# A change to a kernel

A Trainium2 kernel in raw Bass. Each change is traced through the code before it is run; then its result is given, and at the end why.

## The inputs

From the reference program:

~~~python
D_MODEL = 1024
BATCH = 1
SEQ = 256
DEPTH = 2
HEAD_DIM = 64
ROPE_DIM = HEAD_DIM // 4
ROPE_THETA = 500000.0
NORM_EPS = 1e-6
NEG = -1e30
BAND_BLOCK = 128
MAX_POS_OFFSET = 4096
NSA_HEADS = D_MODEL // HEAD_DIM
NSA_KV_HEADS = 4
NSA_GROUP = NSA_HEADS // NSA_KV_HEADS
CMP_BLOCK = 32
CMP_STRIDE = 16
CMP_HIDDEN = 4 * HEAD_DIM
SEL_BLOCK = 64
SEL_TOPN = 8
FORCE_SCORE = 1e4
WIN = 512
NSA_Q_CHUNK = 64
NSA_IN = NSA_HEADS * HEAD_DIM + 6 * NSA_KV_HEADS * HEAD_DIM + 3 * NSA_HEADS
DIL_PATTERNS = ((128, 1), (512, 4), (2048, 16))
N_DIL = len(DIL_PATTERNS)
DIL_HEADS = D_MODEL // HEAD_DIM
DIL_IN = N_DIL * 3 * DIL_HEADS * HEAD_DIM
D_FF = ((8 * D_MODEL + 3 * 256 - 1) // (3 * 256)) * 256
N_NSA_LAYERS = (DEPTH + 1) // 2
N_DIL_LAYERS = DEPTH // 2
kernel_name = 'hybrid_nsa_dilated_swiglu_trunk'
_drawn_inputs = setup_inputs
def setup_inputs(seed: int = 0) -> dict:
    key = jax.random.key(seed)
    ks = jax.random.split(key, 20)
    f32 = jnp.float32
    def nrm(k, shape, fan_in):
        return jax.random.normal(k, shape, f32) * (fan_in ** -0.5)
    def gain(k, shape):
        return 1.0 + 0.02 * jax.random.normal(k, shape, f32)
    nA, nB = N_NSA_LAYERS, N_DIL_LAYERS
    x = jax.random.normal(ks[0], (BATCH, SEQ, D_MODEL), f32)
    positions = (jax.random.randint(ks[1], (BATCH, 1), 0, MAX_POS_OFFSET, jnp.int32)
                 + jnp.arange(SEQ, dtype=jnp.int32)[None, :])
    return {
        'x': x,
        'positions': positions,
        'norm_mix_pre': gain(ks[2], (DEPTH, D_MODEL)),
        'norm_mix_post': gain(ks[3], (DEPTH, D_MODEL)),
        'norm_ffn_pre': gain(ks[4], (DEPTH, D_MODEL)),
        'norm_ffn_post': gain(ks[5], (DEPTH, D_MODEL)),
        'ffn_w_gu': nrm(ks[6], (DEPTH, D_MODEL, 2 * D_FF), D_MODEL),
        'ffn_w_down': nrm(ks[7], (DEPTH, D_FF, D_MODEL), D_FF),
        'nsa_w_in': nrm(ks[8], (nA, D_MODEL, NSA_IN), D_MODEL),
        'nsa_cmp_pos': 0.1 * jax.random.normal(ks[9], (nA, CMP_BLOCK, HEAD_DIM), f32),
        'nsa_cmp_wk1': nrm(ks[10], (nA, CMP_BLOCK * HEAD_DIM, CMP_HIDDEN), CMP_BLOCK * HEAD_DIM),
        'nsa_cmp_wk2': nrm(ks[11], (nA, CMP_HIDDEN, HEAD_DIM), CMP_HIDDEN),
        'nsa_cmp_wv1': nrm(ks[12], (nA, CMP_BLOCK * HEAD_DIM, CMP_HIDDEN), CMP_BLOCK * HEAD_DIM),
        'nsa_cmp_wv2': nrm(ks[13], (nA, CMP_HIDDEN, HEAD_DIM), CMP_HIDDEN),
        'nsa_w_o': nrm(ks[14], (nA, NSA_HEADS * HEAD_DIM, D_MODEL), NSA_HEADS * HEAD_DIM),
        'dil_w_in': nrm(ks[15], (nB, D_MODEL, DIL_IN), D_MODEL),
        'dil_w_o': nrm(ks[16], (nB, DIL_HEADS * HEAD_DIM, D_MODEL), DIL_HEADS * HEAD_DIM),
    }
def setup_inputs(seed=0):
    import zlib
    import numpy as np
    out = dict(_drawn_inputs(seed))
    spreads = {}
    factors = {'norm_ffn_post': 3.511}
    for name, (base, spread) in spreads.items():
        noise = np.random.default_rng([zlib.crc32(name.encode()), seed]).standard_normal(out[name].shape)
        drawn = base * np.exp(spread * noise) if base else spread * noise
        out[name] = __import__('jax').numpy.asarray(drawn.astype(out[name].dtype))
    for name, factor in factors.items():
        out[name] = (out[name] * factor).astype(out[name].dtype)
    return out
~~~

## The kernel

This version passes the check below. Parts that the changes do not touch are left out, as marked.

~~~python
from contextlib import ExitStack
import numpy as np
import concourse.bass as bass
from concourse import mybir
ALU = mybir.AluOpType
ACT = mybir.ActivationFunctionType
AX = mybir.AxisListType.X
F32 = mybir.dt.float32
F32R = mybir.dt.float32r
BF16 = mybir.dt.bfloat16
I32 = mybir.dt.int32
P = 128
D = 1024
S = 256
MT = S // P
KT = D // P
DH = 64
H = D // DH
HK = 4
G = H // HK
FF = 2816
FJ = FF // 256
EPS = 1e-6
NEG = -1e30
SCALE = DH ** -0.5
ROT = DH // 4
THETA = 500000.0
# ... lines 28 to 34 stand in the diff
TWO_PI = 6.283185307179586
MAGIC = 12582912.0
INF = 3.0e38
RS_MAGIC, RS_A, RS_K = float(0x5F210000), 1.207094421068867, 1.3861413103946667
N_CMPKV, N_SEL, N_WIN, N_Q0, N_W1, N_Q1, N_NSAO = 0, 2, 4, 6, 8, 10, 12
N_FFN0 = 16
FFN_PIECES = 3 * FJ
N_DIL = N_FFN0 + FFN_PIECES
N_DILO = N_DIL + 36
N_FFN1 = N_DILO + 4
N_END = N_FFN1 + FFN_PIECES
DIL_G = 4
DIL_N = 384
QK, V01, V2 = "qk", "v01", "v2"
def dil_chunks(g):
    qk = [(QK, p) for p in range(3)]
    if g == 0:
        return qk + [(V01, 0), (V2, 0)]
    return [(V01, 0)] + [(V2, 0)] * (g == 2) + qk
class Tile:
    def __init__(self, e, g, chunk, kind, pat, m, qk_no):
        self.e, self.g, self.chunk, self.kind, self.pat, self.m, self.qk_no = e, g, chunk, kind, pat, m, qk_no
def dil_tiles():
    tiles, chunk, qk_no = [], 0, 0
    for g in range(DIL_G):
        kinds = dil_chunks(g)
        order = [(i, m) for i in range(len(kinds)) for m in range(MT)]
        if g == 0:
            order[1], order[2] = order[2], order[1]
        for i, m in order:
            kind, pat = kinds[i]
            tiles.append(Tile(len(tiles), g, chunk + i, kind, pat, m, qk_no if kind == QK else None))
            qk_no += kind == QK
        chunk += len(kinds)
    return tiles
TILES = dil_tiles()
LAST_E = len(TILES)
N_TURNS = sum(x.kind == QK for x in TILES)
def pair_start(g, t):
    slots = [2 * x.e for x in TILES if x.g == g + 1]
    return slots[0] + 2 + (3 if len(slots) == 8 else 4) * t
def pairs_at(s, phase):
    return [(g, t) for g in range(DIL_G - 1) for t in range(4) if pair_start(g, t) + phase == s]
def value_phase(g, t):
    return 3 if t < 3 and pair_start(g, 1) - pair_start(g, 0) == 3 else 4
def values_at(s):
    return [(g, t) for g in range(DIL_G - 1) for t in range(4) if pair_start(g, t) + value_phase(g, t) == s]
class Piece:
    def __init__(self, n0):
        self.n0 = n0
    def __add__(self, k):
        return Piece(self.n0 + k)
    @property
    def slot(self):
        return self.n0 % RING
    def loaded(self):
        return 16 * (self.n0 // RING + 1)
    @property
    def woven(self):
        if N_DIL <= self.n0 < N_DILO:
            return True
        for first in (N_FFN0, N_FFN1):
            k = self.n0 - first
            if 0 <= k < FFN_PIECES - 1:
                return k < 2 or (k - 2) % 3 < 2
        return False
    @property
    def split_no(self):
        return self.n0 - 2 if self.n0 >= N_Q1 else self.n0
    def halves(self, k):
        return 2 * self.split_no + k
def view(t, off, dims, p0=0, n=P):
    width = int(np.prod(t.shape[1:]))
    return bass.AP(t, p0 * width + off, [[width, n]] + [list(d) for d in dims])
def build(nc, x, positions, norm_mix_pre, norm_mix_post, norm_ffn_pre, norm_ffn_post, ffn_w_gu,
          ffn_w_down, nsa_w_in, nsa_cmp_pos, nsa_cmp_wk1, nsa_cmp_wk2, nsa_cmp_wv1, nsa_cmp_wv2,
          nsa_w_o, dil_w_in, dil_w_o, out):
    ctx = ExitStack()
    with ctx:
        place = [(int(nc.sbuf_base) + 31) // 32 * 32]
        def sb(name, shape, dt=F32, at=None):
            size = int(np.prod(shape[1:])) * mybir.dt.size(dt)
            if at is None:
                at = place[0]
                place[0] = (at + size + 31) // 32 * 32
            assert at + size <= nc.sbuf_usable_end, name
            return nc.alloc_sbuf_tensor_at(name, shape, dt, offset=at)
        def zone(size):
            at = place[0]
            place[0] = at + size
            return at
        at_hi = place[0]
        w_hi = sb("w_hi", [P, RING, PIECE], F32R)
        w1_k = sb("w1_k", [P, RING, PIECE], at=at_hi)
        at_lo = zone(RING * PIECE * 4)
        w_lo = sb("w_lo", [P, RING, PIECE], F32R, at=at_lo)
        w_raw = sb("w_raw", [P, RING, PIECE], at=at_lo)
        h = sb("h", [P, MT, D])
        at_tmp = zone(MT * D * 4)
# ... lines 134 to 142 stand in the diff
        w2v = sb("w2v", [P, 2, DH], at=at_gp + 1024)
        hid_k = sb("hid_k", [P, 2, 64], at=at_gp + 1536)
        e_hid = sb("e_hid", [P, 256], at=at_gp + 2048)
        gates_t = sb("gates_t", [48, S], at=at_gp + 2048)
# ... lines 147 to 152 stand in the diff
        gw_raw = sb("gw_raw", [P, KT, P], at=at_a + 12288)
        qu_t = sb("qu_t", [P, H // 4, S], at=at_a + 8192)
        tb = sb("tb", [P, 16, 2, HK, 16], at=at_a + 12288)
        probs_b = sb("probs_b", [P, 4, 512], at=at_a + 12288)
        k_both = sb("k_both", [P, 2, HK, S], at=at_a + 20480)
        v_nsa = sb("v_nsa", [P, 2, MT, HK * DH], at=at_a + 28672)
        vc_bd = sb("vc_bd", [P, 2, 2 * G * DH], at=at_a + 32768)
        pc_t = sb("pc_t", [P, 2 * MT, P], at=at_a + 36864)
        junk_nsa = [sb("junk_nsa0", [P, D], at=at_a + 8192), sb("junk_nsa1", [P, D], at=at_a + 40960)]
        stage_nsa = sb("stage_nsa", [P, MT, 512], at=at_a + 40960)
        qk_t = sb("qk_t", [P, 4, 4, S], at=at_a)
        v0 = sb("v0", [P, 2, MT, 4 * DH], at=at_a + 16384)
        v12 = sb("v12", [P, 3, MT, 2, 4 * DH], at=at_a + 20480)
        ot_hi_s = sb("ot_hi_s", [P, 6, S], F32R, at=at_a + 32768)
        ot_lo_s = sb("ot_lo_s", [P, 6, S], F32R, at=at_a + 38912)
        silu = sb("silu", [P, MT, 256], at=at_a)
        hs = sb("hs", [P, MT, 256], at=at_a + 2048)
        junk = sb("junk", [P, 2, D], at=at_a + 4096)
        h_rows = nc.dram_tensor("h_rows", (S, D), F32, kind="Internal").ap()
        at_s = zone(10240)
        st_hi = sb("st_hi", [P, 512], F32R, at=at_s)
        st_lo = sb("st_lo", [P, 512], F32R, at=at_s + 2048)
        end_hi = sb("end_hi", [P, 512], F32R, at=at_s + 4096)
        end_lo = sb("end_lo", [P, 512], F32R, at=at_s + 6144)
        stage_rot = sb("stage_rot", [P, MT, 512], at=at_s)
        stage_dil = sb("stage_dil", [P, 2, 512], at=at_s)
        p_t2 = sb("p_t2", [P, 2, 512], at=at_s + 4096)
        mask_nsa = sb("mask_nsa", [P, 2 * P], BF16, at=at_s + 9216)
        mask_c = sb("mask_c", [P, MT, 16], at=at_s + 9728)
        valid_c = sb("valid_c", [P, MT, 16], at=at_s + 9856)
        cos2 = sb("cos2", [P, MT, ROT], at=at_s + 9984)
        sin2 = sb("sin2", [P, MT, ROT], at=at_s + 10112)
        at_m = zone(2048)
        mask_dil = sb("mask_dil", [P, MT, DIL_N], BF16, at=at_m)
        hid_v = sb("hid_v", [P, 2 * HK, G, 16], at=at_m)
        p_cmp = sb("p_cmp", [P, MT, H, 16], at=at_m)
        ident = sb("ident", [P, P + 1])
        bd_mask = sb("bd_mask", [P, 2 * G])
        g_t = sb("g_t", [P, 48])
        inv_f = sb("inv_f", [P, ROT // 2])
        kc_bd = sb("kc_bd", [P, HK, 32])
        gates = sb("gates", [P, MT, 48])
        rs = sb("rs", [P, 2 * MT])
        ssq = sb("ssq", [P, 3 * MT])
        nt = sb("nt", [P, 6, 2])
        rs_perm = sb("rs_perm", [P, MT])
        rs_v = sb("rs_v", [P, 2, 2, MT])
        of_class = sb("of_class", [P, 2])
        mn = sb("mn", [P, 8, 2])
        l_u = sb("l_u", [P, 8, 2])
        rl = sb("rl", [P, 8, 2])
        mx_c = sb("mx_c", [P, MT, H])
        l_c = sb("l_c", [P, MT, H])
        pos_i = sb("pos_i", [P, MT], I32, at=at_a + 8192)
        pos_f = sb("pos_f", [P, MT], at=at_a + 8256)
        ang = sb("ang", [P, MT, 8], at=at_a + 8320)
        turns = sb("turns", [P, MT, 8], at=at_a + 8448)
        half_pi = sb("half_pi", [P, MT, 8], at=at_a + 8576)
        rope_a = sb("rope_a", [P, 8, ROT], at=at_s + 8192)
        rope_b = sb("rope_b", [P, 8, ROT], at=at_s + 8704)
        ps = ctx.enter_context(nc.psum_tensor("ps", [P, 8, 512], F32))
        def bank(b, off=0, n=512):
            return ps[:, b, off:off + n]
        def xt_bank(b, m, half):
            return {0: 4 + 2 * m + half, 2: 4 + m + 2 * half}.get(b, 6 + half)
# ... lines 218 to 239 left out
        def ot_home(kt):
            return (ot_hi_s, ot_lo_s, kt) if kt < 6 else (xt_hi, xt_lo, kt)
        def dil_unit(i):
            return i // 2, i % 2
        def ot_dst(g, lo, c, n):
            t = ot_home(2 * g)
            pitch = t[lo].shape[-1]
            return view(t[lo], t[2] * pitch + c, [[pitch, 2], [1, n]])
        def ot_src(c, n):
            return view(ps, OT_BANK * 512 + c, [[S, 2], [1, n]])
# ... lines 250 to 278 left out
        proj_done = [sem(f"proj_done{i}") for i in range(2)]
# ... lines 280 to 310 left out
        def _(sp):
            def load(pc, *parts):
                for k, (src, c, dims) in enumerate(parts):
# ... lines 314 to 317 left out
            def chunk(n, w, c0, between=None):
                wv = w.rearrange("(k p) c -> p k c", p=P)
                for half in range(2):
                    if half and between:
                        between()
                    load(n + half, *[(wv[:, 4 * half + k:4 * half + k + 2, bass.ds(c0, 512)], 512 * k,
# ... lines 324 to 331 left out
            sp.dma_start(pos_i[:, :], bass.AP(positions.tensor, 0, [[1, P], [P, 2]]),
# ... lines 333 to 336 left out
            def cmp_w1(pc, half):
                sp.wait_ge(piece_used, pc.n0 - RING + 1)
                for k, (w, dst) in enumerate(((nsa_cmp_wk1, w1_k), (nsa_cmp_wv1, w_raw))):
# ... lines 340 to 350 left out
            def ffn_loads(n0, layer):
                gu = ffn_w_gu[layer].rearrange("(k p) (s c) -> p k s c", p=P, s=2)
                dn = ffn_w_down[layer].rearrange("(k p) c -> p k c", p=P)
                def gu_load(pc, j):
                    for half in range(2):
                        load(pc + half, *[(gu[:, 4 * half:4 * half + 4, s, bass.ds(j * 256, 256)], 256 * s,
                                           [[512, 4], [1, 256]]) for s in range(2)])
                def dn_load(pc, j):
                    load(pc, *[(dn[:, bass.ds(j * 2 + k, 1), :], D * k, [[D, 1], [1, D]]) for k in range(2)])
                def step(pc, j):
                    gu_load(pc, j)
                    dn_load(pc + 2, j - 1)
                gu_load(Piece(n0), 0)
                step(Piece(n0 + 2), 1)
                for it in range((FJ - 3) // 2):
                    for s in range(2):
                        step(Piece(n0 + 5 + 6 * it + 3 * s), it * 2 + (2 + s))
                step(Piece(n0 + 3 * FJ - 4), FJ - 1)
                dn_load(Piece(n0 + FFN_PIECES - 1), FJ - 1)
            out_proj(N_NSAO, nsa_w_o)
            ffn_loads(N_FFN0, 0)
            wv_dil = dil_w_in[0].rearrange("(k p) c -> p k c", p=P)
            def dil_chunk(n, cols):
                for half in range(2):
                    load(Piece(n + half), *[(wv_dil[:, 4 * half:4 * half + 4, c:c + 256], 256 * k,
                                             [[512, 4], [1, 256]]) for k, c in enumerate(cols)])
            n = N_DIL
            for g in range(DIL_G):
                for kind, pat in dil_chunks(g):
                    c = g * 4 * DH
                    dil_chunk(n, {QK: (3 * D * pat + c, 3 * D * pat + D + c),
                                  V01: (2 * D + c, 5 * D + c),
                                  V2: (8 * D + c, 8 * D + c + 4 * DH)}[kind])
                    n += 2
            out_proj(N_DILO, dil_w_o)
            ffn_loads(N_FFN1, 1)
            for q in range(2 * MT):
                m, half = q // 2, q % 2
                sp.wait_ge(h_ready[4][half], m + 1)
                sp.dma_start(out[0].rearrange("(p m) c -> m p c", m=MT)[m, :, half * 512:(half + 1) * 512],
                             h[:, m, half * 512:(half + 1) * 512]).then_inc(out_stored, 16)
            sp.wait_ge(out_stored, 16 * 2 * MT)
        @block.gpsimd
        def _(pool):
            done = [0]
            def link(ins):
                done[0] += 1
                ins.then_inc(pool_step, 1)
                pool.wait_ge(pool_step, done[0])
            link(pool.memset(ident[:, :], 0.0))
            pool.affine_select(out=ident[:, 0:P], in_=ident[:, 0:P], compare_op=ALU.not_equal, fill=1.0,
                               base=0, pattern=[[-1, P]], channel_multiplier=1).then_inc(ident_ready, 1)
            pool.memset(ident[0:1, P:P + 1], 1.0)
            pool.memset(gw_raw[:, :, 48:P], 0.0).then_inc(gate_zero, 1)
            for i in range(ROT // 2):
                f = float(np.float32(THETA) ** np.float32(-2.0 * i / ROT))
                ins = pool.memset(inv_f[:, i:i + 1], f)
            ins.then_inc(rope_ready, 1)
            link(pool.memset(mask_nsa[:, :], 0.0))
            pool.affine_select(out=mask_nsa[:, P:2 * P], in_=mask_nsa[:, P:2 * P], compare_op=ALU.is_ge,
                               fill=-NEG, base=0, pattern=[[-1, P]], channel_multiplier=1)\
                .then_inc(masks_ready, 1)
            for t, good, bad in ((mask_c, 0.0, NEG), (valid_c, 1.0, 0.0)):
                link(pool.memset(t[:, :, :], good))
                pool.affine_select(out=t[:, :, :], in_=t[:, :, :], compare_op=ALU.is_ge, fill=bad,
                                   base=-(CMP - 1), pattern=[[P, MT], [-STRIDE, 16]],
                                   channel_multiplier=1).then_inc(masks_ready, 1)
            link(pool.memset(kc_bd[:, :, :], 0.0))
            link(pool.memset(bd_mask[:, :], 1.0))
            link(pool.affine_select(out=bd_mask[:, :], in_=bd_mask[:, :], compare_op=ALU.is_ge, fill=0.0,
                                    base=0, pattern=[[-16, 2 * G]], channel_multiplier=1))
            pool.affine_select(out=bd_mask[:, :], in_=bd_mask[:, :], compare_op=ALU.is_ge, fill=0.0,
                               base=15, pattern=[[16, 2 * G]], channel_multiplier=-1).then_inc(masks_ready, 1)
# ... lines 424 to 430 stand in the diff
            pool.wait_ge(pct_psum, 2)
            link(pool.memset(mask_dil[:, :, :], 0.0))
            for cls in range(2):
                rows = slice(64 * cls, 64 * cls + 64)
                for m in range(MT):
                    p0 = mask_dil[rows, m, 0:256].rearrange("p (b q) -> p b q", b=2)
                    link(pool.affine_select(out=p0, in_=p0, compare_op=ALU.is_ge, fill=-NEG,
                                            base=m + 2 * cls, pattern=[[-1, 2], [-2, P]], channel_multiplier=4))
                    link(pool.affine_select(out=p0, in_=p0, compare_op=ALU.is_ge, fill=-NEG,
                                            base=128 - m - 2 * cls, pattern=[[1, 2], [2, P]], channel_multiplier=-4))
                p1 = mask_dil[rows, 0, 256 + cls:DIL_N:2]
                p2 = mask_dil[rows, 0, 257 - cls:DIL_N:2]
                link(pool.affine_select(out=p1, in_=p1, compare_op=ALU.is_ge, fill=-NEG,
                                        base=0, pattern=[[-1, 64]], channel_multiplier=1))
                link(pool.memset(p2, -NEG))
                for d in range(0, 64, 4):
                    link(pool.affine_select(out=p2, in_=p2, compare_op=ALU.not_equal, fill=0.0,
                                            base=cls - 1 - d, pattern=[[-1, 64]], channel_multiplier=1))
                    if cls == 0:
                        last = mask_dil[rows, 0, DIL_N - 1:DIL_N]
                        link(pool.affine_select(out=last, in_=last, compare_op=ALU.not_equal, fill=0.0,
                                                base=-d, pattern=[[-1, 1]], channel_multiplier=1))
            link(pool.tensor_copy(mask_dil[:, 1, 256:DIL_N], mask_dil[:, 0, 256:DIL_N]))
            pool.sem_inc(dilmask_ready, 1)
# ... lines 455 to 468 stand in the diff
                if isinstance(n, int):
                    n = Piece(n)
                if n.n0 >= N_END:
                    return
                for k in halves:
                    act.wait_ge(raw_loaded[n.slot][k], n.loaded())
                    if k == 0 and n.woven:
                        act.wait_ge(raw_loaded[n.slot][1], n.loaded())
                    c = 1024 * k
                    act.activation(w_hi[:, n.slot, c:c + 1024], w_raw[:, n.slot, c:c + 1024], ACT.Copy)\
                       .then_inc(hi_ready, 1)
            def xt_out(b, m, half, gain):
                act.wait_ge(xt_psum[b], 2 * m + half + 1)
                for k in range(4):
                    kt = 4 * half + k
                    src, dst = xt_views(b, m, half, kt, xd_hi if b == 2 else xt_hi)
                    ins = act.activation(dst, src, ACT.Copy, scale=g_t[:, 8 * gain + kt:8 * gain + kt + 1])
                ins.then_inc(xt_hi_ready[b], 1)
            squares = []
            def square(b, src, total, done, value):
                k = len(squares)
                if k >= 2:
                    act.wait_ge(*squares[k - 2])
                squares.append((done, value))
                dst = tmp[:, k % 2, :] if b == 0 else junk_nsa[k % 2][:, :] if b == 1 else junk[:, k % 2, :]
                act.activation(dst[:, 0:src.shape[-1]], src, ACT.Square,
                               accum_out=ssq[:, total:total + 1]).then_inc(done, 1)
            def h_squares(b, m):
                square(b, h[:, m, :], m, sq_h[b], m + 1)
            act.dma_start(rows[0][:, :], norm_mix_pre.rearrange("l (k p) -> (l k) p", p=P))\
               .then_inc(rows_loaded[0], 16)
            act.dma_start(rows[1][0:16, :], norm_ffn_pre.rearrange("l (k p) -> (l k) p", p=P))\
               .then_inc(rows_loaded[1], 16)
            act.dma_start(rows[1][16:32, :], nsa_cmp_pos[0].rearrange("(k a) d -> k (a d)", a=2))\
               .then_inc(rows_loaded[1], 16)
            act.wait_ge(ident_ready, 1)
            act.activation(rs[:, MT:MT + 1], ident[:, 0:1], ACT.Copy)
            act.wait_ge(gt_ready, 1)
            xt_out(0, 0, 0, 0)
            split(0)
            xt_out(0, 0, 1, 0)
            split(1)
            xt_out(0, 1, 0, 0)
            xt_out(0, 1, 1, 0)
            act.wait_ge(x_loaded[0], 16)
            h_squares(0, 0)
            act.wait_ge(x_loaded[1], 16)
            h_squares(0, 1)
            split(2)
            act.wait_ge(gw_loaded, 16)
            act.wait_ge(gate_zero, 1)
            act.activation(gw_hi[:, :, :], gw_raw[:, :, :], ACT.Copy).then_inc(gw_hi_ready, 1)
            ev = [0]
            def proj_evac(dsts):
                e = ev[0]
                m = e % 2
                if e < 2:
                    act.wait_ge(rs_ready[0], m + 1)
                act.wait_ge(proj_done[0], e + 1)
                for dst, src in dsts(m):
                    ins = act.activation(dst, src, ACT.Copy, scale=rs[:, m:m + 1])
                ins.then_inc(proj_out[0], 1)
                ev[0] += 1
            def twice(stage, m, c):
# ... lines 533 to 552 left out
            def pair_k(m, b):
                act.wait_ge(turned[0], m + 1)
                act.activation(view(pair, m * P, [[S, 4], [1, P]], n=64),
                               view(ps, b * 512, [[P, 4], [1, P]], n=64), ACT.Copy)
                lo = 1 if m == 0 else 0
                act.activation(view(pair, m * P - 1 + lo, [[S, 4], [1, P - lo]], p0=64, n=64),
                               view(ps, b * 512 + lo, [[P, 4], [1, P - lo]], p0=64, n=64), ACT.Copy)\
# ... lines 560 to 626 left out
            def ot_hi_nsa(g, j0=0, j1=4):
                r, cols = g // 2, slice(g % 2 * P, g % 2 * P + P)
                act.wait_ge(pv_done[0], g + 1 + (j0 > 0))
                act.activation(xt_hi[:, 4 * r + j0:4 * r + j1, cols], quads(OT_BANK)[:, j0:j1, :], ACT.Copy)\
# ... lines 631 to 694 left out
            def ffn(layer, n0):
                b = 1 + 2 * layer
                def silu_step(j, m):
                    act.wait_ge(gu_done[layer], ffn_order(j, m) + 1)
                    act.activation(silu[:, m, :], bank(gu_bank(j, m), 0, 256), ACT.Silu, scale=rs[:, m:m + 1])\
                       .then_inc(silu_done[layer], 1)
                def ht_out(j, m):
                    act.wait_ge(ht_psum[layer], ffn_order(j, m) + 1)
                    act.activation(view(st_of(j)[0], m * P, [[S, 2], [1, P]]),
                                   bank(6 + m, 0, 256).rearrange("p (a t) -> p a t", a=2), ACT.Copy)\
                       .then_inc(ht_hi[layer], 1)
# ... lines 706 to 715 left out
                gain = 2 + layer
# ... lines 717 to 747 left out
                if layer == 0:
# ... lines 749 to 770 left out
            def dil_evac(x):
                act.wait_ge(proj_done[1], x.e + 1)
# ... lines 773 to 791 left out
            def dil_turn_out(x):
# ... lines 793 to 795 left out
                at = qk_slot(x.g, x.pat) * 4 * S
                src = (2 + x.qk_no % 2) * 512
                for hp in range(2):
                    act.activation(view(qk_t, at + hp * S + 32 * x.m, [[P, 2], [64, 2], [1, 32]]),
                                   view(ps, src + P * hp, [[1, 2], [2, 2], [4, 32]]), ACT.Copy, scale=-SCALE)
                at, src = at + 2 * S, src + 2 * P
                if x.pat == 2 and x.m == 0:
                    act.activation(view(qk_t, at + P - 1, [[S, 2], [P, 2], [1, 1]]),
                                   view(ps, src, [[P, 2], [1, 2], [2, 1]]), ACT.Copy)
                    ins = act.activation(view(qk_t, at, [[S, 2], [P, 2], [1, 63]]),
                                         view(ps, src + 2, [[P, 2], [1, 2], [2, 63]]), ACT.Copy)
                else:
                    ins = act.activation(view(qk_t, at + x.m * 64 - (x.pat == 2), [[S, 2], [P, 2], [1, 64]]),
# ... lines 809 to 813 left out
            def dil_ot_hi(g, c=0, n=S):
# ... lines 815 to 843 left out
            for e in range(4, LAST_E):
# ... lines 845 to 897 left out
        def _(dve):
# ... lines 899 to 914 left out
            def rsqrt(totals, dst):
                v, hv, hk, y, t, y15 = (nt[:, i, 0:1] for i in range(6))
                if len(totals) == 1:
                    link(dve.tensor_scalar(v, totals[0], D * EPS, None, ALU.add))
                else:
                    link(dve.scalar_tensor_tensor(v, totals[0], D * EPS, totals[1], ALU.add, ALU.add))
# ... lines 921 to 925 left out
                dve.tensor_scalar(y15, y, 1.5 * RS_K * float(D) ** 0.5, None, ALU.mult)
# ... lines 927 to 929 left out
            def rsqrt_two(totals, of_h, dst):
                v, y, t, y15 = (nt[:, i, :] for i in range(4))
                dve.tensor_scalar(nt[:, 0, 1:2], of_h, D * EPS, None, ALU.add)
                link(dve.scalar_tensor_tensor(nt[:, 0, 0:1], totals[0], D * EPS, totals[1], ALU.add, ALU.add))
# ... lines 934 to 937 left out
                dve.tensor_scalar(y15, y, 1.5 * RS_K * float(D) ** 0.5, None, ALU.mult)
# ... lines 939 to 946 left out
            def xt_lo_out(b, m, half, gain):
                dve.wait_ge(xt_hi_ready[b], 2 * m + half + 1)
                for k in range(4):
                    kt = 4 * half + k
                    src, dst = xt_views(b, m, half, kt, xd_lo if b == 2 else xt_lo)
                    _, hi = xt_views(b, m, half, kt, xd_hi if b == 2 else xt_hi)
                    ins = dve.scalar_tensor_tensor(dst, src, g_t[:, 8 * gain + kt:8 * gain + kt + 1],
                                                   hi.bitcast(F32), ALU.mult, ALU.subtract)
# ... lines 955 to 1007 left out
            def pair_copy(m, b):
                t = view(ps, b * 512, [[P, 4], [1, P]], n=64)
                dve.tensor_copy(view(pair, HK * S + m * P, [[S, 4], [1, P]], n=64), t)
                lo = 1 if m == 0 else 0
                return dve.tensor_copy(
                    view(pair, HK * S + m * P - 1 + lo, [[S, 4], [1, P - lo]], p0=64, n=64),
                    view(ps, b * 512 + lo, [[P, 4], [1, P - lo]], p0=64, n=64))
            def blocks(kv):
                for k0 in (0, 8):
                    ins = dve.tensor_tensor(view(tb, k0 * 2 * 64 + kv * 64, [[2 * 64, 8], [16, HK], [1, NC]]),
                                            view(pair, kv * HK * S + 2 * k0, [[2, 8], [S, HK], [STRIDE, NC]]),
# ... lines 1019 to 1105 left out
                dve.tensor_scalar(p, p, rl[:, w % 4, 0:1], None, ALU.mult).then_inc(normed[1], 1)
            def ot_lo_nsa(g, j0=0, j1=4):
                r, cols = g // 2, slice(g % 2 * P, g % 2 * P + P)
                dve.wait_ge(ot_hi[0], g + 1 + (j0 > 0))
                dve.tensor_tensor(xt_lo[:, 4 * r + j0:4 * r + j1, cols],
                                  bank(OT_BANK).rearrange("p (a t) -> p a t", a=4)[:, j0:j1, :],
                                  xt_hi[:, 4 * r + j0:4 * r + j1, cols].bitcast(F32), ALU.subtract)\
                   .then_inc(ot_ready[0], 1)
            hid_silu()
            split(10)
            rope(0, 7, stage_rot, 0, 8, 0)
            hid_copies()
            split(11, (0,))
            dve.wait_ge(masks_ready, 4)
            mask_pair_nsa(0)
            vc_blocks()
            mask_pair_nsa(1)
            rope(0, 8, stage_rot, 1, 8, 1)
            norm_nsa(0)
            mask_pair_nsa(2)
            split(11, (1,))
            norm_nsa(1)
            mask_pair_nsa(3)
            cmp_scores(0)
            norm_nsa(2)
            mask_pair_nsa(4)
            norm_nsa(3)
            cmp_probs(0)
            mask_pair_nsa(5)
            norm_nsa(4)
            split(12, (0,))
            rope(0, 9, stage_rot, 0, 8, 0)
            mask_pair_nsa(6)
            ot_lo_nsa(0)
            norm_nsa(5)
            split(12, (1,))
            split(13, (0,))
            mask_pair_nsa(7)
            norm_nsa(6)
            split(13, (1,))
            mask_pair_nsa(8)
            split(14, (0,))
            rope(0, 10, stage_rot, 1, 8, 1)
            norm_nsa(7)
            mask_pair_nsa(9)
            split(14, (1,))
            norm_nsa(8)
            ot_lo_nsa(1)
            mask_pair_nsa(10)
            norm_nsa(9)
            mask_pair_nsa(11)
            split(15, (0,))
            cmp_scores(1)
            norm_nsa(10)
            mask_pair_nsa(12)
            cmp_probs(1)
            norm_nsa(11)
            mask_pair_nsa(13)
            split(15, (1,))
            norm_nsa(12)
            ot_lo_nsa(2)
            mask_pair_nsa(14)
            split(16, (0,))
            norm_nsa(13)
            mask_pair_nsa(15)
# ... lines 1171 to 1181 stand in the diff
                sums = [ssq[:, total:total + 1], ssq[:, total + 1:total + 2]]
                if next_h is None:
                    link(rsqrt(sums, rs[:, MT + m:MT + m + 1]))
                else:
                    dve.wait_ge(sq_h[next_h], 1)
                    rsqrt_two(sums, ssq[:, 0:1], view(rs, 2 * MT - 1, [[1 - 2 * MT, 2]]))\
                        .then_inc(rs_ready[next_h], 1)
                    dve.wait_ge(rs_ready[next_h], 1)
                dve.scalar_tensor_tensor(h[:, m, 0:512], tmp[:, m, 0:512], rs[:, MT + m:MT + m + 1],
                                         h[:, m, 0:512], ALU.mult, ALU.add).then_inc(h_ready[b][0], 1)
# ... lines 1192 to 1198 stand in the diff
                def hs_step(j, m):
                    dve.wait_ge(silu_done[layer], ffn_order(j, m) + 1)
                    dve.scalar_tensor_tensor(hs[:, m, :], bank(gu_bank(j, m), 256, 256), rs[:, m:m + 1],
                                             silu[:, m, :], ALU.mult, ALU.mult).then_inc(hs_ready[layer], 1)
                def ht_out(j, m):
                    dve.wait_ge(ht_hi[layer], ffn_order(j, m) + 1)
                    hi = view(st_of(j)[0], m * P, [[S, 2], [1, P]])
                    dve.tensor_tensor(view(st_of(j)[1], m * P, [[S, 2], [1, P]]),
                                      bank(6 + m, 0, 256).rearrange("p (a t) -> p a t", a=2),
                                      hi.bitcast(F32), ALU.subtract).then_inc(ht_ready[layer], 1)
                def step(j, nx):
                    split(nx)
                    split(nx + 1, (0,))
                    hs_step(j, 0)
                    split(nx + 1, (1,))
                    split(nx + 2, (0,))
                    ht_out(j - 1, 1)
                    ht_out(j, 0)
                    split(nx + 2, (1,))
                    hs_step(j, 1)
                b, gain = 1 + 2 * layer, 2 + layer
                hs_step(0, 0)
                xt_lo_out(b, 1, 0, gain)
                xt_lo_out(b, 1, 1, gain)
                ht_out(0, 0)
                hs_step(1, 0)
                split(Piece(n0 + 4))
                h_rs(b, 1)
                split(Piece(n0 + 5))
                hs_step(0, 1)
                ht_out(1, 0)
                split(Piece(n0 + 6))
                ht_out(0, 1)
                hs_step(1, 1)
                split(Piece(n0 + 7))
                for it in range((FJ - 3) // 2):
                    for s in range(2):
                        step(it * 2 + (2 + s), Piece(n0 + 8 + 6 * it + 3 * s))
                j, nx = FJ - 1, Piece(n0 + 3 * FJ - 1)
                split(nx)
                ht_out(j - 1, 1)
                split(nx + 1, (0,))
                hs_step(j, 0)
                split(nx + 1, (1,))
                ht_out(j, 0)
                split(nx + 2, (0,))
                gain_post(2 + 2 * layer, 0)
                add_post(2 + 2 * layer, 0)
                split(nx + 2, (1,))
                hs_step(j, 1)
                ht_out(j, 1)
                if layer == 0:
                    xt_lo_out(2, 0, 0, 1)
                    xt_lo_out(2, 0, 1, 1)
                gain_post(2 + 2 * layer, 1)
                add_post(2 + 2 * layer, 1, next_h=2 if layer == 0 else None)
                split(n0 + FFN_PIECES + 2)
                if layer == 0:
                    dve.wait_ge(xt_ready[2], 2)
                    dve.tensor_copy(xd_hi[:, :, S:S + 2], xd_hi[:, :, 0:2])
                    dve.tensor_copy(xd_lo[:, :, S:S + 2], xd_lo[:, :, 0:2]).then_inc(xt_padded, 1)
            norm_nsa(15)
            split(17, (1,))
            gain_post(1, 0)
# ... lines 1263 to 1308 left out
            def dil_ot_lo(g, c=0, n=S):
# ... lines 1310 to 1336 left out
            for e in range(4, LAST_E):
# ... lines 1338 to 1396 left out
        def _(pe):
# ... lines 1398 to 1416 left out
            def gemm(b, m, pc, first, last, done=None, mid=None, need=None, cols=None, half_done=None,
                     hi=xt_hi, lo=xt_lo):
                for half in range(2):
# ... lines 1420 to 1424 left out
                    for u in range(4):
# ... lines 1426 to 1429 left out
                        ins = three(bank(b), hi[:, kt, at], lo[:, kt, at],
                                    w_hi[:, p.slot, c:c + 512], w_lo[:, p.slot, c:c + 512],
                                    kt == 0, kt == KT - 1)
# ... lines 1433 to 1462 left out
            def nsa_gemm(e, n, mid=None):
# ... lines 1464 to 1467 left out
                gemm(m, m, Piece(n), m == 0, m == 1, done=proj_done[0], need=need,
                     mid=mid)
            def turn_cmp(m, banks):
                pe.wait_ge(proj_out[0], m + 1)
                for stage, b in zip((stage_nsa, stage_rot), banks):
# ... lines 1473 to 1486 left out
            def compress():
                for kt in range(16):
# ... lines 1489 to 1492 left out
                    for kv, w1 in enumerate((w1_k, w_raw)):
# ... lines 1494 to 1499 left out
            def first_gemm():
# ... lines 1501 to 1503 left out
                for half in range(2):
# ... lines 1505 to 1508 left out
                    for u0 in (0, 2):
                        pe.wait_ge(hi_ready, p.halves(u0 // 2 + 1))
                        for kt in (4 * half + u0, 4 * half + u0 + 1):
                            product(kt, xt_hi, w_hi, start=kt == 0)
                        if u0 == 0:
                            pe.wait_ge(xt_ready[0], half + 1)
                        for kt in (4 * half + u0, 4 * half + u0 + 1):
                            product(kt, xt_lo, w_hi)
                    for u0 in (0, 2):
                        pe.wait_ge(lo_ready, p.halves(u0 // 2 + 1))
                        for kt in (4 * half + u0, 4 * half + u0 + 1):
                            ins = product(kt, xt_hi, w_lo, stop=kt == KT - 1)
                ins.then_inc(proj_done[0], 1)
# ... lines 1522 to 1528 left out
            for kt in range(KT):
                ins = three(bank(3, 0, 256), gw_hi[:, kt, :], gw_lo[:, kt, :],
                            xt_hi[:, kt, 0:S], xt_lo[:, kt, 0:S], kt == 0, kt == KT - 1)
# ... lines 1532 to 1548 left out
            def q_part(e, kts):
                n, m = (N_Q0, N_Q1)[e // 8], e % 2
                for kt in kts:
# ... lines 1552 to 1559 left out
                    ins = three(bank(m), xt_hi[:, kt, cols], xt_lo[:, kt, cols],
                                w_hi[:, p.slot, 512 * u:512 * u + 512], w_lo[:, p.slot, 512 * u:512 * u + 512],
                                kt == 0, kt == KT - 1)
                    if kt == KT - 1:
                        ins.then_inc(proj_done[0], 1)
# ... lines 1565 to 1641 left out
            def o_part(b, n, m, c, kts, need):
                for kt in kts:
# ... lines 1644 to 1646 left out
                    hi, lo, at = need(m, kt)
                    cols = slice(m * P, (m + 1) * P)
                    ins = three(bank(2 * m + c), hi[:, at, cols], lo[:, at, cols],
                                w_hi[:, p.slot, 512 * u:512 * u + 512], w_lo[:, p.slot, 512 * u:512 * u + 512],
                                kt == 0, kt == KT - 1)
                    if kt == KT - 1:
# ... lines 1653 to 1656 left out
            def o_nsa(m, c, *kts):
                def need(m, kt):
# ... lines 1659 to 1666 left out
                    return xt_hi, xt_lo, kt
# ... lines 1668 to 1795 left out
            def ffn(layer, n0):
                b = 1 + 2 * layer
                def gu(j, m, pc, mid=None, need=None):
                    gemm(gu_bank(j, m), m, pc, m == 0, m == 1, done=gu_done[layer], mid=mid, need=need)
                def ht_turn(j, m):
                    pe.wait_ge(hs_ready[layer], ffn_order(j, m) + 1)
                    for k in range(2):
                        ins = turn(6 + m, k, hs[:, m, P * k:P * k + P])
                    ins.then_inc(ht_psum[layer], 1)
                def down(j, m, pc, first=False, last=False, mid=None):
                    s_hi, s_lo = st_of(j)
                    pe.wait_ge(ht_ready[layer], ffn_order(j, m) + 1)
                    if m == 0:
                        pe.wait_ge(lo_ready, pc.halves(2))
                    for i in range(4):
                        k, n = (i % 2, i // 2) if last else (i // 2, i % 2)
                        c = k * D + 512 * n
                        cols = slice(k * S + m * P, k * S + (m + 1) * P)
# ... lines 1814 to 1824 left out
                def step(j, pc):
# ... lines 1826 to 1830 left out
                    pe.wait_ge(hs_ready[layer], ffn_order(j - 1, 1) + 1)
# ... lines 1832 to 1859 left out
                if layer == 0:
# ... lines 1861 to 1876 left out
            def dil_gemm(x, mid, need=None):
# ... lines 1878 to 1883 left out
                gemm(x.e % 2, x.m, Piece(N_DIL + 2 * x.chunk), x.m == 0, x.m == 1, done=proj_done[1],
                     cols={QK: None, V01: slice(x.m, S, 2), V2: slice(x.m + 2, S + 2, 2)}[x.kind],
                     need=need, mid=mid, hi=xd_hi, lo=xd_lo)
# ... lines 1887 to 1895 left out
            def head(g, pat, t, j, c, n, step=1):
                return view(qk_t, (qk_slot(g, pat) * 4 + 2 * t + j // 2) * S + c, [[step, n]],
                            p0=DH * (j % 2), n=DH)
            def dil_scores(g, t):
# ... lines 1900 to 1902 left out
                for odd, w in enumerate(ws):
                    j = 2 * hp + odd
                    mm(bank(score_bank(w), 0, S), head(g, 0, 0, j, m * P, P), head(g, 0, 1, j, 0, S), True, True)
                for pat in (1, 2):
                    for cls in range(2):
                        for odd, w in enumerate(ws):
# ... lines 1909 to 1921 left out
            def dil_pv(g, t):
# ... lines 1923 to 1926 left out
                c = OT_BANK * 512 + hp * S + m * P
                for mk in range(MT):
                    for odd, w in enumerate(ws):
# ... lines 1930 to 1932 left out
                for cls in range(2):
                    for odd, w in enumerate(ws):
# ... lines 1935 to 1972 left out
            for e in range(4, LAST_E):
# ... lines 1974 to 2029 left out
def kernel(**inputs):
# ... lines 2031 to 2039 left out
    out = nc.dram_tensor("out_h", (1, S, D), F32, kind="ExternalOutput").ap()
# ... lines 2041 to 2043 left out
~~~

## The check

Each version is built for the chip and then run in the instruction-level simulator with its race detector on. The run must end, and the outputs must be finite and agree with the reference within bounds. A version can fail by a data race, a semaphore race, a deadlock, NaN or inf, wrong values, a read of memory that it has not written, or a refusal by the build. The simulator fills memory that was never written with NaN and refuses most reads of bytes that still belong to an earlier tile. The race detector takes semaphore waits and drains, with what follows from them, as order. Queue order serves between TensorE's matmuls and transposes, except in the row-tile case below; on another engine it does not order a compute instruction's write after an earlier compute instruction's read, whatever the distance. It also counts as data races, when nothing orders them, two engines on one PSUM bank and 32-partition quadrant, reads included; two matmuls from different row tiles of one tiling mode into one bank and quadrant; and two Pool instructions in which different Q7 cores both read or both write the same 16 partitions, the cores being counted from each operand's start partition. A wait on an engine's compute instruction covers its earlier compute instructions. Most reads of SBUF or PSUM bytes last written under another tensor's name are refused, padding included.

## Change 1, to the kernel above

~~~diff
--- before.py
+++ after.py
@@ -28,7 +28,7 @@
 CMP, STRIDE = 32, 16
 NC = (S - CMP) // STRIDE + 1
 PIECE = 2048
-XT_PITCH = S + 16
+XT_PITCH = S + 64
 RING = 7
 PAIRS_NSA = MT * H // 2
 AHEAD = 3
@@ -134,9 +134,10 @@
         tmp = sb("tmp", [P, MT, D], at=at_tmp)
         probs = sb("probs", [P, 4, 512], at=at_tmp)
         pair = sb("pair", [P, 2, HK, S], at=at_tmp)
-        at_xt = [zone(KT * XT_PITCH * 4) for k in range(2)]
-        xt_hi, xt_lo = (sb(f"xt_{k}", [P, KT, S], F32R, at=at) for k, at in zip(("hi", "lo"), at_xt))
-        xd_hi, xd_lo = (sb(f"xd_{k}", [P, KT, XT_PITCH], F32R, at=at) for k, at in zip(("hi", "lo"), at_xt))
+        at_xt = zone(2 * KT * S * 4 + 1024)
+        xt_hi, xt_lo = (sb(f"xt_{k}", [P, KT, S], F32R, at=at_xt + i * KT * S * 4) for i, k in enumerate(("hi", "lo")))
+        xd_hi, xd_lo = (sb(f"xd_{k}", [P, KT, XT_PITCH], F32R, at=at_xt + i * KT * XT_PITCH * 4)
+                        for i, k in enumerate(("hi", "lo")))
         at_gp = zone(D * 4)
         g_post = sb("g_post", [P, D], at=at_gp)
         w2k = sb("w2k", [P, 2, 2, DH], at=at_gp)
@@ -147,6 +148,7 @@
         hid_r = sb("hid_r", [P, 256], at=at_gp + 3072)
         rows = [sb("rows_mix", [16, P], at=at_gp + 3072), sb("rows_rest", [32, P], at=at_gp + 3584)]
         at_a = zone(45056)
+        g_ffn = sb("g_ffn", [P, D], at=at_a + 12288)
         q_t = sb("q_t", [P, H // 2, S], at=at_a)
         gw_hi = sb("gw_hi", [P, KT, P], F32R, at=at_a)
         gw_lo = sb("gw_lo", [P, KT, P], F32R, at=at_a + 4096)
@@ -424,7 +426,7 @@
             pool.wait_ge(gw_ready, 1)
             pool.memset(tb[:, :, :, :, :], 0.0).then_inc(tb_zero, 1)
             def post_gain(b, w, layer):
-                pool.dma_start(g_post[:, :], bass.AP(w.tensor, layer * D, [[0, P], [1, D]]))\
+                pool.dma_start((g_post, g_ffn)[b == 2][:, :], bass.AP(w.tensor, layer * D, [[0, P], [1, D]]))\
                     .then_inc(gp_loaded[b - 1], 16)
             pool.wait_ge(kc_sum, 1)
             post_gain(1, norm_mix_post, 0)
@@ -455,14 +457,17 @@
             nexts = {1: (norm_ffn_post, 0), 2: (norm_mix_post, 1), 3: (norm_ffn_post, 1)}
             for b in range(1, 4):
                 pool.wait_ge(h_ready[b][1], MT)
-                post_gain(b + 1, *nexts[b])
-                if b == 2:
+                if b != 2:
+                    post_gain(b + 1, *nexts[b])
+                else:
                     pool.wait_ge(h_ready[2][0], MT)
                     pool.dma_start(h_rows.rearrange("(m p) c -> p m c", m=MT), h[:, :, :]).then_inc(h_saved, 16)
                     pool.wait_ge(h_saved, 16)
                     pool.wait_ge(xt_psum[2], 2 * MT)
                     pool.wait_ge(sq_h[2], MT)
                     pool.dma_start(h[:, :, :], h_rows.rearrange("(p m) c -> p m c", m=MT)).then_inc(h_permuted, 16)
+                    pool.wait_ge(proj_done[1], LAST_E)
+                    post_gain(b + 1, *nexts[b])
         @block.scalar
         def _(act):
             def split(n, halves=(0, 1)):
@@ -1171,11 +1176,13 @@
             split(16, (1,))
             norm_nsa(14)
             split(17, (0,))
+            def gain_of(b):
+                return g_ffn if b == 2 else g_post
             def gain_post(b, m):
                 if m == 0:
                     dve.wait_ge(gp_loaded[b - 1], 16)
                 dve.wait_ge(sq_post[b], 2 * m + 1)
-                dve.tensor_tensor(tmp[:, m, 0:512], bank(2 * m), g_post[:, 0:512], ALU.mult)
+                dve.tensor_tensor(tmp[:, m, 0:512], bank(2 * m), gain_of(b)[:, 0:512], ALU.mult)
             def add_post(b, m, between=None, next_h=None):
                 dve.wait_ge(sq_post[b], 2 * m + 2)
                 total = MT + 2 * m
@@ -1192,7 +1199,7 @@
                 if between:
                     between()
                 link(dve.scalar_tensor_tensor(tmp[:, m, 512:D], bank(2 * m + 1), rs[:, MT + m:MT + m + 1],
-                                              g_post[:, 512:D], ALU.mult, ALU.mult))
+                                              gain_of(b)[:, 512:D], ALU.mult, ALU.mult))
                 dve.tensor_tensor(h[:, m, 512:D], h[:, m, 512:D], tmp[:, m, 512:D], ALU.add)\
                    .then_inc(h_ready[b][1], 1)
             def ffn(layer, n0):
~~~

### Trace

1. The diff, hunk by hunk.
   - `XT_PITCH` goes from 272 to 320 elements per kt row of `xd_hi`/`xd_lo`.
   - `at_xt` becomes one zone. `xt_lo` and `xd_lo` get new offsets in it.
   - `g_ffn` [P, 1024] F32 is a new name at `at_a + 12288`.
   - `post_gain` on Pool picks `g_ffn` for b == 2, else `g_post`.
   - In the Pool loop at b == 2, `post_gain(3, ...)` moves behind the h save/reload and behind a new `pool.wait_ge(proj_done[1], LAST_E)`.
   - On VectorE, `gain_of(b)` replaces `g_post` in `gain_post` and `add_post`.

2. Space. The old pair of zones was 2 * 8 * 272 * 4 = 17408 bytes. The new zone is 2 * 8 * 256 * 4 + 1024 = 17408. `at_gp` and everything behind it keep their addresses, and `g_ffn` lies inside the 45056 bytes of `at_a`. No growth.

3. Layout relative to `at_xt`. `xt_hi` is [0, 8192), `xt_lo` [8192, 16384), `xd_hi` [0, 10240) and `xd_lo` [10240, 20480). `at_gp` starts at 17408, so `xd_lo` covers the first 3072 bytes of `g_post`. `xd_hi` now also covers the first 2048 bytes of `xt_lo`. Two new overlaps result. `xd_hi` and `xd_lo` do not overlap each other, nor do the two `xt` tensors.

4. Does writing `xd_hi` destroy `xt_lo` while layer 0 still needs it? ScalarE writes `xd_hi` in `xt_out(2, ...)` behind `act.wait_ge(xt_psum[b], 2 * m + half + 1)`, an increment by TensorE transposes. The last readers of both `xt` tensors are the `gu` gemms, where `three` takes hi and lo together. The placement of the transposes is left out, but the old `xd_hi`, with pitch 272, already landed on `xt_hi` columns of m = 1 (row kt=1 began at `xt_hi` row 1, column 16). The same gemm that had to be over for `xt_hi` is the one that reads `xt_lo`. The TensorE page of the Trainium skill says matmuls start and complete in program order, so the transpose count covers both reads.

5. Does `xd_lo` meet live `g_post` data? The b=1 gain is last read in `add_post(1, 1)` by `link(dve.scalar_tensor_tensor(... gain_of(b)[:, 512:D] ...))`. A link makes VectorE wait for that instruction, which also covers the earlier reads. `xt_lo_out(2, 0, 0, 1)` comes at the end of `ffn(0)`, long after. The b=2 gain no longer lives there. Other names in `at_gp` (`w2v`, `hid_k`, `gates_t`) were already overwritten by the b=1 load. Closed.

6. When does `g_post` return? `post_gain(3)` now follows `proj_done[1] >= LAST_E`. Counting tiles: g=0 has 5 chunks, g=1 has 4, g=2 has 5, g=3 has 4; that is 18 chunks times MT = 36. ScalarE waits `proj_done[1], x.e + 1`, so tile 35 brings it to 36. The semaphore reaches the awaited value and not before the last gemm on `xd_hi`/`xd_lo`. TensorE in turn waits for the VectorE writers of `xd_lo`, so the DMA comes after writes and reads alike.

7. Can this wait close a cycle? Pool issues the `h_permuted` DMA before it, and mask building lies earlier in the queue. What remains behind it is gain 3, needed at `gain_post(3, 0)` after the dilated output projection, and gain 4. No printed step before projection 36 needs either. The h save now starts earlier, but keeps its waits on `h_ready[2][0]` and `h_ready[2][1]`, and the reload keeps its waits on `h_saved`, `xt_psum[2]` and `sq_h[2]`. No deadlock.

8. Name selection. `(g_post, g_ffn)[b == 2]` gives `g_post` for 1, `g_ffn` for 2, `g_post` for 3 and 4. `gain_of(b)` gives the same. `gain_post(2, 0)` waits `gp_loaded[1]` at 16, so the full 4096 bytes are written under `g_ffn` before the read. It is an SBUF operand like the old one.

9. Who else holds `at_a` [12288, 16384)? `gw_raw`, `tb` and `probs_b` are of the first layer; the load waits for `h_ready[1][1]` at 2, behind the output projection, which needs every attention result. In `ffn(0)`, `silu` is [0, 2048), `hs` [2048, 4096), `junk` [4096, 12288): all stop at 12288. `junk_nsa` ends at 12288 or starts at 40960. `v0` starts at 16384. Only `qk_t` [0, 16384) overlaps later, and there exactly slot 3.

10. Can ScalarE write `qk_t` slot 3 before the last `g_ffn` read in `add_post(2, 1)`? Tiles 0 and 1 are both m = 0 (`order[1], order[2]` swapped), and `rs_ready[next_h]` is incremented before that read, so an early turn is conceivable. `qk_slot` and the first turns are left out. Group 0 has three patterns for four slots, so slot 3 need not be among its slots, but the printed lines do not fix this. For an m = 1 tile, its row scale needs the square sum of `h` for m = 1. That needs `h_ready[2][1]`, incremented after the linked `g_ffn` read. So only tiles 0 and 1 could be exposed; from the second tile row on, the order holds.

11. The pad. `xd_hi[:, :, S:S + 2]` are columns 256 and 257 of pitch 320. The V2 read `slice(m + 2, S + 2, 2)` stops at 257. Columns 258 to 319 are never read in the printed lines. `xt_views` is left out, but receives the `xd` tensor itself.

12. Going back to `xt`. `ot_home` puts group 3 in `xt_hi`/`xt_lo` rows 6 and 7, bytes [6144, 8192) and [14336, 16384), inside both `xd` tensors. Group 3's scores need its three QK chunks, which end with tile 35, so its output follows all `xd` gemms on TensorE. `ot_dst` takes its pitch from the `xt` shape, 256. Layer 1's `xt` writes come later still.

13. Weighing. Each new overlap has a printed order, except that slot 3 rests partly on the unseen `qk_slot`. The riskiest new access is the b=3 gain DMA over `xd_lo`, closed by `pool.wait_ge(proj_done[1], LAST_E)`. The forecast is that the version passes, with a race on `g_ffn` against `qk_t` as the remaining possibility.

Verdict before the run: it passes the check (chance of passing: 82 in 100).

### Result

The version passed the check. It also gave the right result on a Trainium2 chip.

## Why change 1 passed

A near version read memory that it had not written, or went out of bounds:

~~~text
RuntimeError: Attempt to read data for sbuf tensor g_post_61 (id: 18) accessed memory that's potentially conflicting with
  - xd_lo_60 (line 121, 
~~~

From that version to this one:

~~~diff
--- before.py
+++ after.py
@@ -149,4 +149,5 @@
         rows = [sb("rows_mix", [16, P], at=at_gp + 3072), sb("rows_rest", [32, P], at=at_gp + 3584)]
         at_a = zone(45056)
+        g_ffn = sb("g_ffn", [P, D], at=at_a + 12288)
         q_t = sb("q_t", [P, H // 2, S], at=at_a)
         gw_hi = sb("gw_hi", [P, KT, P], F32R, at=at_a)
@@ -426,5 +427,5 @@
             pool.memset(tb[:, :, :, :, :], 0.0).then_inc(tb_zero, 1)
             def post_gain(b, w, layer):
-                pool.dma_start(g_post[:, :], bass.AP(w.tensor, layer * D, [[0, P], [1, D]]))\
+                pool.dma_start((g_post, g_ffn)[b == 2][:, :], bass.AP(w.tensor, layer * D, [[0, P], [1, D]]))\
                     .then_inc(gp_loaded[b - 1], 16)
             pool.wait_ge(kc_sum, 1)
@@ -1176,9 +1177,11 @@
             norm_nsa(14)
             split(17, (0,))
+            def gain_of(b):
+                return g_ffn if b == 2 else g_post
             def gain_post(b, m):
                 if m == 0:
                     dve.wait_ge(gp_loaded[b - 1], 16)
                 dve.wait_ge(sq_post[b], 2 * m + 1)
-                dve.tensor_tensor(tmp[:, m, 0:512], bank(2 * m), g_post[:, 0:512], ALU.mult)
+                dve.tensor_tensor(tmp[:, m, 0:512], bank(2 * m), gain_of(b)[:, 0:512], ALU.mult)
             def add_post(b, m, between=None, next_h=None):
                 dve.wait_ge(sq_post[b], 2 * m + 2)
@@ -1197,5 +1200,5 @@
                     between()
                 link(dve.scalar_tensor_tensor(tmp[:, m, 512:D], bank(2 * m + 1), rs[:, MT + m:MT + m + 1],
-                                              g_post[:, 512:D], ALU.mult, ALU.mult))
+                                              gain_of(b)[:, 512:D], ALU.mult, ALU.mult))
                 dve.tensor_tensor(h[:, m, 512:D], h[:, m, 512:D], tmp[:, m, 512:D], ALU.add)\
                    .then_inc(h_ready[b][1], 1)
~~~

The easiest place to break is the b=2 gain. Counted from the zone's start, `xd_lo` spans 10240 to 20480 and `at_gp` begins at 17408, so `xd_lo` covers the first 3072 bytes of `g_post`. In `ffn(0)`, VectorE issues `xt_lo_out(2, 0, 0, 1)` and `xt_lo_out(2, 0, 1, 1)`, which write `xd_lo`, and only then `gain_post(2, 1)` and `add_post(2, 1, ...)`, which still read the b=2 gain.

`return g_ffn if b == 2 else g_post`, with the matching `(g_post, g_ffn)[b == 2]` in the DMA, moves that gain to `at_a + 12288`, clear of `silu`, `hs` and `junk`.

The near version lacks exactly these lines. Its message names a read of `g_post_61` conflicting with `xd_lo_60`. The first read of `g_post` issued behind those writes is `gain_post(2, 1)`, whose `g_post[:, 0:512]` lies wholly in the covered bytes. The deciding rule is the check's: most reads of bytes last written under another tensor's name are refused, this VectorE read among them.

The b=3 gain reuses `g_post` safely, because `pool.wait_ge(proj_done[1], LAST_E)` holds its DMA until all 36 projection tiles are done.

The trace in hindsight. The forecast was right. Step 5 decided it: "The b=2 gain no longer lives there" names what the near version lacked, and step 8 checked that writer and reader choose the same buffer. Step 13 instead ranks the b=3 gain DMA as riskiest; the near run exposes the b=2 reads.

Recounted: 17408 bytes of zone, overlaps of 2048 and 3072 bytes, 18 chunks and 36 tiles.

Steps 4, 6, 7, 10 and 11 lean partly on left-out lines: the transposes, the gemm waits, `qk_slot`, `xt_views`. The result settles step 10's doubt about `g_ffn` against `qk_t`: the detector found no race. It also rules out the deadlock that step 7 asked about.

To carry over. When a tensor's pitch grows until it overlaps a neighbouring buffer, list every read of that buffer issued after the first write of the grown tensor, and check that each value still needed has moved or is reloaded after the last use.
